# A change to a kernel

A Trainium2 kernel in raw Bass. Each change is traced through the code before it is run; then its result is given, and at the end why.

## The inputs

From the reference program:

~~~python
D_MODEL = 1024
BATCH = 1
SEQ = 1024
DEPTH = 1
DEC_BATCH = 8
DEC_SEQ = 4
PAST_LEN = 2048
PAGE_SIZE = 128
CONV_CH = 512
CONV_W = 31
N_HEADS = 8
HEAD_DIM = 64
N_KV = 2
Q_PER_KV = N_HEADS // N_KV
ROPE_DIM = HEAD_DIM // 4
ROPE_THETA = 500000.0
CMP_BLOCK = 64
SEL_BLOCK = CMP_BLOCK
N_SEL = 16
WINDOW = 512
WIN_BLOCK = 128
CMP_HID = 2 * HEAD_DIM
D_MIX = CONV_CH + N_HEADS * HEAD_DIM
COL_Q = N_HEADS * HEAD_DIM
COL_KV = 2 * N_KV * HEAD_DIM
COL_GATE = 3 * N_HEADS
D_IN = 2 * CONV_CH + COL_Q + 3 * COL_KV + COL_GATE
N_GROUPS = 4
EXPERTS_PER_GROUP = 8
N_EXPERTS = N_GROUPS * EXPERTS_PER_GROUP
TOP_K = 2
D_EXPERT = 512
MOE_CHUNK = 128
RMS_EPS = 1e-6
LN_EPS = 1e-5
NEG_INF = -1e30
ATT_SCALE = HEAD_DIM ** -0.5
kernel_name = 'hymba_conformer_nsa_hmoe_step'
~~~

The reference program's inputs, by name, type and shape:

~~~text
x_prompt: float32 [1, 1024, 1024]
x_sample: float32 [8, 4, 1024]
cache_cmp_kv: float32 [1, 160, 128, 2, 2, 64]
cache_sel_kv: float32 [1, 160, 128, 2, 2, 64]
state_win_kv: float32 [1, 8, 512, 2, 2, 64]
state_conv: float32 [1, 8, 30, 512]
page_table: int32 [8, 16]
ln1: float32 [1, 1024]
w_in: float32 [1, 1024, 2328]
conv_dw_w: float32 [1, 31, 512]
conv_dw_b: float32 [1, 512]
conv_ln_g: float32 [1, 512]
conv_ln_b: float32 [1, 512]
cmp_pos_emb: float32 [1, 64, 2, 64]
w_cmp_k1: float32 [1, 64, 64, 128]
w_cmp_k2: float32 [1, 128, 64]
w_cmp_v1: float32 [1, 64, 64, 128]
w_cmp_v2: float32 [1, 128, 64]
out_norm_conv: float32 [1, 512]
out_norm_att: float32 [1, 512]
w_out: float32 [1, 1024, 1024]
ln2: float32 [1, 1024]
w_router_group: float32 [1, 1024, 4]
w_router_expert: float32 [1, 1024, 32]
w_exp_gate: float32 [1, 32, 1024, 512]
w_exp_up: float32 [1, 32, 1024, 512]
w_exp_down: float32 [1, 32, 512, 1024]
ln_final: float32 [1024]
~~~

## The kernel

This version passes the check below. Parts that the changes do not touch are left out, as marked.

~~~python
from contextlib import ExitStack
import concourse.bass as bass
import numpy as np
from concourse import mybir
ALU = mybir.AluOpType
ACT = mybir.ActivationFunctionType
AX = mybir.AxisListType
F32 = mybir.dt.float32
I32 = mybir.dt.int32
U32 = mybir.dt.uint32
P = 128
D = 1024
SEQ = 1024
NB, NS = 8, 4
PAST = 2048
PAGE = 128
CH, TAPS = 512, 31
KV, R, HD = 2, 4, 64
# ... lines 19 to 22 left out
NQ = 8
TOKENS = SEQ + NB * NS
SCALE = HD ** -0.5
NEG = -1e30
CMP = 64
PBLK = SEQ // CMP
SBLK = PAST // CMP
NSEL = 16
PAGES = PAST // PAGE
HALF = 4 * PAGES
EXPERTS, GROUPS, DE = 32, 4, 512
ROUNDS = EXPERTS
COLS = 2 * ROUNDS
RMS_EPS, LN_EPS = 1e-6, 1e-5
def rows(t):
    return P if t < NQ else NB * NS
def const_table():
    parts, at = [], {}
    def put(name, a):
        full = np.zeros((P, a.shape[1]), np.float32)
        full[:a.shape[0]] = a
        at[name] = (sum(x.shape[1] for x in parts), a.shape[1])
        parts.append(full)
# ... lines 46 to 56 left out
    put("cmp_ok", valid.reshape(P, NQ * PBLK))
    put("eps", np.tile(np.array([[RMS_EPS, LN_EPS]]), (P, 1)))
    b4, g, r, t = p // 32, p // 16 % 2, p // 4 % 4, p % 4
    own = np.full((P, 2, NB, NS), NEG)
    for half in range(2):
        for i in range(P):
# ... lines 63 to 69 stand in the diff
    put("pick_token", pick.reshape(NB * NS, 2 * P))
    put("own_head", np.arange(8)[None, :] == (g * R + r)[:, None])
    put("rep_block", np.arange(PBLK)[:, None] == (p % PBLK)[None, :])
    put("before", p[:, None] < p[None, :])
    put("ones", np.ones((P, P)))
    put("down4", np.tile(GROUPS - np.arange(GROUPS), (P, 1)))
    put("down32", np.tile(EXPERTS - np.arange(EXPERTS), (P, 1)))
    put("token", (np.arange(TILES)[None, :] * P + p[:, None]).astype(np.float32))
    steps = 128.0 * np.arange(9)
    put("steps", np.tile(np.concatenate([steps, steps + 64.0]), (P, 1)))
    put("chunk", np.tile(np.arange(COLS, dtype=np.float32), (P, 1)))
    put("upper", (p[:, None] >= P // 2).astype(np.float32))
# ... lines 82 to 88 stand in the diff
    def __init__(self, eng, sem, count):
        self.eng, self.sem, self.count = eng, sem, count
    def __call__(self, ins):
        self.count[0] += 1
        ins.then_inc(self.sem, 1)
        self.eng.wait_ge(self.sem, self.count[0])
def build(nc, a):
    _, const_at, const_small = const_table()
    with ExitStack() as ctx:
# ... lines 98 to 101 left out
        ps = ctx.enter_context(nc.psum_tensor("ps", [P, 8, 512], F32))
# ... lines 103 to 106 left out
        def sem(name):
            if name not in semaphores:
                semaphores[name] = nc.alloc_semaphore(name)
            return semaphores[name]
# ... lines 111 to 114 left out
                pass
        top = [0]
        def take(n):
            top[0] += n
            return top[0] - n
        def flat(off, n):
# ... lines 121 to 127 stand in the diff
        A4 = take(5304)
        AQ = take(8192)
        AC = take(2000)
        def con(name, n=P):
            o, w = const_at[name]
            return CON[:n, o:o + w]
        ident = con("ident")
# ... lines 135 to 138 left out
        gates = stat(TILES * 24).rearrange("p (t c) -> p t c", c=24)
# ... lines 140 to 157 left out
        kcT_s = flat(AC, 256)
        vc_s = flat(AC + 256, 1024).rearrange("p (b n) -> p b n", b=NB)
        vc_p = flat(AC + 1296, 128)
        q_diag = flat(AC + 1424, 256).rearrange("p (b n) -> p b n", b=NB)
        kT_new = flat(AC + 1680, 64).rearrange("p (w n) -> p w n", w=2)
        v_new = flat(AC + 1744, 256).rearrange("p (w n) -> p w n", w=2)
        pages = flat(A1, 18688).rearrange("p (s n) -> p s n", n=256)
# ... lines 165 to 172 left out
        count = {k: [0] for k in ("dve", "act", "pool")}
# ... lines 174 to 181 left out
        left = [[(c, j) for j in range(TAPS)] for c in range(2)]
# ... lines 183 to 189 left out
        def page_places(eng, cache, first):
            return [eng.value_load(page_row[0:1, first + q:first + q + 1], min_val=0, max_val=cache.shape[0] - 1)
                    for q in range(PAGES)]
        def load_pages(eng, cache, places, into, event, part=slice(0, 256)):
            for q, place in enumerate(places):
                eng.dma_start(into(q), cache[bass.ds(place, 1)].rearrange("a p n -> (a p) n")[:, part])\
                   .then_inc(sem(event), 16)
# ... lines 197 to 271 left out
                def turn(t):
                    n = rows(t)
                    pe.wait_ge(sem("roped"), t + 1)
                    if t >= 1:
                        pe.wait_ge(sem("qk_copied"), t)
                        pe.wait_ge(sem("cmp_copied"), t)
                    s = p_sb[:n, t % 2, :]
                    for r in range(R):
                        pe.transpose(ps[:, 6, r * P:r * P + n], s[:, r * P:(r + 1) * P], ident[:n, :n])
                    for w in range(2):
                        o = 512 + 256 * (w + 1)
                        mm = pe.transpose(ps[:, 7, w * P:w * P + n], s[:, o:o + P], ident[:n, :n])
                    mm.then_inc(sem("qk_turned"), 1)
                    if t < NQ:
                        pe.wait_ge(sem("qk_copied"), t + 1)
                        pe.wait_ge(sem("doubled"), t + 1)
                        for o in range(0, 512, P):
                            mm = pe.transpose(ps[:, 6, o:o + P], xin[:, t % 2, o:o + P], ident)
                        mm.then_inc(sem("cmp_turned"), 1)
# ... lines 291 to 328 left out
                                   bias=con("eps")[:n, 0:1]).then_inc(sem("sd_ready"), 1)
# ... lines 330 to 417 left out
                chain = Chain(dve, sem("dve_chain"), count["dve"])
# ... lines 419 to 554 left out
        A2b = A2 + TILES * CH
# ... lines 556 to 576 left out
        with nc.Block() as block:
# ... lines 578 to 652 left out
                act.activation(csd, mv[:, :, 1], ACT.Sqrt, bias=con("eps")[:, 1:2]).then_inc(sem("conv_sd"), 1)
# ... lines 654 to 664 left out
                act.activation(csd, css, ACT.Sqrt, bias=con("eps")[:, 0:1]).then_inc(sem("conv_sd"), 1)
# ... lines 666 to 679 left out
            def _(dve):
                chain = Chain(dve, sem("dve_chain"), count["dve"])
# ... lines 682 to 716 left out
                dve.tensor_copy(kcT_s, ps[:, 0, 0:2 * P]).then_inc(sem("blocks_out"), 1)
                dve.wait_ge(sem("blocks_out"), 1)
            @block.gpsimd
            def _(pool):
# ... lines 721 to 734 left out
                pool.wait_ge(sem("conv_out"), 16 * (1 + NS))
        att = flat(A4, TILES * 512).rearrange("p (t n) -> p t n", n=512)
# ... lines 737 to 777 left out
        def turn_bank(kind, n):
            return (4, 5, 7)[turn_place[kind, n] % 3]
        def copier(c):
            h, o, _ = chunk_list[c]
            return "dve" if (h % 2 == 0) == (o > 0) else "act"
        def copied_by(engine, c):
# ... lines 784 to 790 stand in the diff
                for b in range(4):
                    load_pages(sp, a["cache_sel"], page_places(sp, a["cache_sel"], b * PAGES),
                               lambda q, b=b: pages[:, PAGES * b + q, :], f"sel_page{b}")
            @block.tensor
            def _(pe):
                def score_blocks(i):
# ... lines 797 to 802 left out
                def turn_blocks(i):
# ... lines 804 to 806 left out
                    pe.transpose(ps[:, 2, 0:P], cmp_s[:, i % 3, :], ident).then_inc(sem("cmp_p_turned"), 1)
                def block_values(i):
                    pe.wait_ge(sem("cmp_p_copied"), i + 1)
                    pe.wait_ge(sem("block_v_ready"), 1)
# ... lines 811 to 832 left out
                pe.wait_ge(sem("block_v_ready"), 1)
# ... lines 834 to 855 left out
                def turn(h):
                    m = keys(h // 2)
                    pe.wait_ge(sem("exp_done"), h + 1)
                    for c in range(first_chunk[h], first_chunk[h + 1]):
                        _, o, n = chunk_list[c]
                        bank_free("chunk", c)
                        for j in range(n):
                            mm = pe.transpose(ps[:, turn_bank("chunk", c), j * P:(j + 1) * P],
                                              probs_of(h, m)[:, (o + j) * P:(o + j + 1) * P], ident)
                        mm.then_inc(sem("turned"), 1)
                def values(p):
                    i, w, r = pairs[p]
                    first, m = span(i, w)
                    last = first_chunk[2 * p + 2] - 1
                    pe.wait_ge(sem("pT_act"), copied_by("act", last))
                    pe.wait_ge(sem("pT_dve"), copied_by("dve", last))
                    if r == 0 and p > 0:
                        pe.wait_ge(sem("out_copied"), p // R)
                    for j in range(m):
                        for g in range(KV):
                            mm = pe.matmul(ps[64 * g:64 * g + 64, 6, r * P:(r + 1) * P],
                                           vals[:, first + j, w, 64 * g:64 * g + 64],
                                           pT[:, (2 * p + g) % 3, j * P:(j + 1) * P],
                                           start=(j == 0), stop=(j == m - 1), tile_position=(0, 64 * g))
                    mm.then_inc(sem("valued"), 1)
# ... lines 881 to 900 left out
            def scores(p, g):
                b, m = score_bank(p, g), keys(p)
                return ps[:, b:b + 2, :].rearrange("p b n -> p (b n)")[:, 0:m * P]
            def copy_turned(eng, copy, name, h):
                for c in range(first_chunk[h], first_chunk[h + 1]):
                    if copier(c) == name:
                        _, o, n = chunk_list[c]
                        eng.wait_ge(sem("turned"), c + 1)
                        if h >= 3:
                            eng.wait_ge(sem("valued"), (h - 3) // 2 + 1)
                        copy(pT[:, h % 3, o * P:(o + n) * P], ps[:, turn_bank("chunk", c), 0:n * P])\
# ... lines 912 to 919 stand in the diff
                    if i < NQ:
                        act.wait_ge(sem("cmp_scored_dve"), i + 1)
                        act.activation(cmp_s[:, i % 3, :], cmp_s[:, i % 3, :], ACT.Exp).then_inc(sem("cmp_exp"), 1)
                    if 1 <= i <= NQ:
                        act.wait_ge(sem("cmp_p_turned"), i)
                        if i >= 3:
# ... lines 926 to 928 left out
                    if i >= 2:
                        act.wait_ge(sem("cmp_out"), i - 1)
                        b = out_bank(i - 2)
                        act.activation(att[:, i - 2, :].rearrange("p (g n) -> p g n", g=KV), ps[:, b:b + 2, 0:256],
                                       ACT.Copy).then_inc(sem("cmp_out_copied"), 1)
                def exp(h):
# ... lines 935 to 943 left out
                    act.activation(probs_of(h, m), scores(p, g), ACT.Exp, bias=neg_max[:, h % 4:h % 4 + 1],
                                   accum_out=sums[:, i % 2, w, R * g + r:R * g + r + 1]).then_inc(sem("exp_done"), 1)
                def copy_out(b):
# ... lines 947 to 949 left out
                    act.activation(outT, ps[:, 6, :], ACT.Copy).then_inc(sem("out_copied"), 1)
                def take(h):
                    copy_turned(act, lambda o, i: act.activation(o, i, ACT.Copy), "act", h)
# ... lines 953 to 964 left out
            def _(dve):
                chain = Chain(dve, sem("dve_chain"), count["dve"])
# ... lines 967 to 969 left out
                dve.tensor_tensor(block_v, ps[:, 5, :], own_block, ALU.mult).then_inc(sem("block_v_ready"), 1)
                def per_head(v):
                    return v.rearrange("p (h n) -> p h n", h=8)
                for i in range(NQ + 1):
# ... lines 974 to 987 left out
                    if i >= 1:
# ... lines 989 to 995 left out
                        if P * k < CMP - 1:
                            ok = con("cmp_ok")[:, PBLK * k:PBLK * k + PBLK].unsqueeze(1).to_broadcast([P, 8, PBLK])
                            ins = dve.tensor_tensor(s, s, ok, ALU.mult)
# ... lines 999 to 1014 left out
                def combine(i, w):
# ... lines 1016 to 1024 left out
                    dve.tensor_tensor(att[:, i, :], att[:, i, :], weighted, ALU.add).then_inc(sem("combined"), 1)
                    dve.wait_ge(sem("combined"), 2 * i + w + 1)
                def take(h):
                    copy_turned(dve, lambda o, i: dve.tensor_copy(o, i), "dve", h)
# ... lines 1029 to 1031 left out
                for p in range(PAIRS):
                    if p >= 6 and p % 4 == 2:
                        combine((p - 6) // 8, (p - 6) // 4 % 2)
                    take(2 * p)
                    for q in scored_at(p):
                        maximum(q)
                    take(2 * p + 1)
                combine(NQ - 1, WIN)
        win_pages = flat(AQ, 4096).rearrange("p (s n) -> p s n", n=256)
# ... lines 1041 to 1260 stand in the diff
        w_out = flat(A1, 8192).rearrange("p (k n) -> p k n", k=KT_)
        mixT = flat(A1 + 8192, 2048).rearrange("p (s k n) -> p s k n", s=2, k=KT_)
        xt = flat(A1 + 10240, 2048).rearrange("p (s n) -> p s n", s=2)
        h_sb = flat(A1 + 12288, 2048).rearrange("p (s n) -> p s n", s=2)
        hT = flat(A1 + 14336, 2048).rearrange("p (s k n) -> p s k n", s=2, k=KT_)
        w_router = flat(A1 + 16384, KT_ * 36).rearrange("p (k n) -> p k n", k=KT_)
# ... lines 1267 to 1269 left out
        with nc.Block() as block:
            @block.sync
            def _(sp):
# ... lines 1273 to 1294 left out
            def _(pe):
# ... lines 1296 to 1392 left out
                                   bias=con("eps")[:n, 0:1]).then_inc(sem("x_sd"), 1)
# ... lines 1394 to 1403 left out
                chain = Chain(dve, sem("dve_chain"), count["dve"])
# ... lines 1405 to 1474 left out
        E_, G_ = EXPERTS, GROUPS
# ... lines 1476 to 1491 left out
        both = flat(wide7 + 1152, 288).rearrange("p (t n) -> p t n", n=E_)
# ... lines 1493 to 1516 left out
        HF = P // 2
# ... lines 1518 to 1762 left out
                chain = Chain(dve, sem("dve_chain"), count["dve"])
# ... lines 1764 to 1900 left out
        YS = 3
# ... lines 1902 to 1927 left out
                chain = Chain(dve, sem("dve_chain"), count["dve"])
# ... lines 1929 to 2020 left out
~~~

## The check

Each version is built for the chip and then run in the instruction-level simulator with its race detector on. The run must end, and the outputs must be finite and agree with the reference within bounds. A version can fail by a data race, a semaphore race, a deadlock, NaN or inf, wrong values, a read of memory that it has not written, or a refusal by the build. The simulator fills memory that was never written with NaN and refuses most reads of bytes that still belong to an earlier tile. The race detector takes semaphore waits and drains, with what follows from them, as order. Queue order serves between TensorE's matmuls and transposes, except in the row-tile case below; on another engine it does not order a compute instruction's write after an earlier compute instruction's read, whatever the distance. It also counts as data races, when nothing orders them, two engines on one PSUM bank and 32-partition quadrant, reads included; two matmuls from different row tiles of one tiling mode into one bank and quadrant; and two Pool instructions in which different Q7 cores both read or both write the same 16 partitions, the cores being counted from each operand's start partition. A wait on an engine's compute instruction covers its earlier compute instructions. Most reads of SBUF or PSUM bytes last written under another tensor's name are refused, padding included.

## Change 1, to the kernel above

~~~diff
--- before.py
+++ after.py
@@ -63,7 +63,9 @@
             own[i, half, 4 * half + b4[i], :t[i] + 1] = 0.0
     put("own", own.reshape(P, 64))
     put("win", np.where(np.arange(512)[None, :] > t[:, None], 0.0, NEG))
-    put("same_query", (b4[:, None] == b4) & (g[:, None] == g) & (t[:, None] == t))
+    query = b4 * 8 + g * 4 + t
+    put("of_query", query[:, None] == np.arange(32)[None, :])
+    put("to_query", (p % 32)[:, None] == query[None, :])
     pick = np.zeros((NB * NS, 2, P))
     for half in range(2):
         pick[(4 * half + b4) * NS + t, half, p] = 1.0
@@ -82,7 +84,8 @@
     small = sum(x.shape[1] for x in parts)
     put("lane", np.tile(np.arange(P, dtype=np.float32), (P, 1)))
     n = np.arange(SBLK)
-    put("earlier", np.tile((n[None, :] < n[:, None]).reshape(1, -1), (P, 1)))
+    upto = 16 * (p // 64)[:, None, None] + np.arange(16)[None, :, None]
+    put("earlier", (n[None, None, :] < upto).reshape(P, 16 * SBLK))
     put("own_block", (p // PBLK)[:, None] == (np.arange(512) // HD)[None, :])
     return np.concatenate(parts, axis=1), at, small
 class Chain:
@@ -121,7 +124,7 @@
             return arena[:, off:off + n]
         CON = flat(take(const_small), const_small)
         gain = flat(take(2560), 2560)
-        small = flat(take(640), 640)
+        small = flat(take(512), 512)
         A2 = take(8448)
         A1 = take(18688)
         A3 = take(4656)
@@ -784,7 +787,10 @@
             return sum(copier(v) == engine for v in range(c + 1))
         def out_bank(i):
             return (3, 6)[i % 2]
-        last_values = flat(A1 + 16384, PAGES * P)
+        def early_keys(b, q):
+            if b == 0:
+                return flat(A1 + 16384 + P * q, P)
+            return gain[:, P * q:P * q + P] if q < 8 else gain[:, 1536 + P * (q - 8):1536 + P * (q - 7)]
         with nc.Block() as block:
             @block.sync
             def _(sp):
@@ -912,8 +918,11 @@
                             .then_inc(sem(f"pT_{name}"), 1)
             @block.gpsimd
             def _(pool):
-                load_pages(pool, a["cache_sel"], page_places(pool, a["cache_sel"], HALF + 3 * PAGES),
-                           lambda q: last_values[:, P * q:P * q + P], "sel_values3", slice(P, 2 * P))
+                for b in range(2):
+                    places = page_places(pool, a["cache_sel"], HALF + b * PAGES)
+                    if b == 1:
+                        pool.wait_ge(sem("block_v_ready"), 1)
+                    load_pages(pool, a["cache_sel"], places, lambda q: early_keys(b, q), f"sel_keys{b}", slice(0, P))
             @block.scalar
             def _(act):
                 for i in range(NQ + 2):
@@ -1041,220 +1050,327 @@
         spT = flat(AQ + 4096, 23 * P).rearrange("p (s n) -> p s n", n=P)
         att_sT = flat(AQ + 4096 + 23 * P, 128).rearrange("p (r n) -> p r n", r=R)
         sample_rows = flat(AQ + 4096 + 23 * P + 128, P)
-        s_sel = flat(A3, PAST + 32)
-        s_win = flat(A3 + 2080, 544)
-        s_cmp = flat(A3 + 2624, 32)
-        imp = flat(A3 + 2656, 32)
-        rank = flat(A3 + 2688, 32)
-        gate_tmp = flat(A3 + 2720, 24).rearrange("p (c h) -> p c h", c=3)
-        st5 = flat(A3 + 2744, 24)
-        earlier = flat(A2b, 1024).rearrange("p (i j) -> p i j", i=SBLK)
-        above = flat(A2b + 1024, 1024).rearrange("p (i j) -> p i j", i=SBLK)
-        equal = flat(A2b + 2048, 1024).rearrange("p (i j) -> p i j", i=SBLK)
+        s_sel = [flat(A3 + 2080 * half, PAST + 32) for half in range(2)]
+        spare_values = flat(A2b, 2048)
+        earlier, above, equal = (flat(A2b + 2048 + 512 * q, 512).rearrange("p (i j) -> p i j", i=16) for q in range(3))
+        s_win = [flat(AQ + 4096 + 23 * P + 256, 544), flat(A2b + 2560, 544)]
+        r5 = [A3 + 4160]
+        def tmp5(n):
+            r5[0] += n
+            return flat(r5[0] - n, n)
+        s_cmp = tmp5(64).rearrange("p (h n) -> p h n", h=2)
+        imp, itself, rank = tmp5(SBLK), tmp5(16), tmp5(16)
+        flags, mask = tmp5(64), tmp5(64).rearrange("p (h n) -> p h n", h=2)
+        gate_tmp, gate5 = tmp5(48).rearrange("p (h c n) -> p h c n", h=2, c=3), tmp5(6).rearrange("p (h c) -> p h c", h=2)
+        cmp_max, cmp_sum = tmp5(2), tmp5(2)
+        max5, sums5, weight5 = (tmp5(6).rearrange("p (h n) -> p h n", h=2) for _ in range(3))
+        forced = tmp5(1)
         OWN_SEL, OWN_WIN, CMP_T = 20, 21, 22
         att_g = gain[:, D:D + 512]
-        junk5 = flat(A2b + 3072, 512)
+        junk5 = s_sel[1][:, 0:512]
         att_ss, att_sd, att_rs = stat(TILES), stat(TILES), stat(TILES)
-        def last_pages(eng, event, part, batches, places=None):
-            for b in batches:
-                places = places or page_places(eng, a["cache_sel"], HALF + b * PAGES)
-                load_pages(eng, a["cache_sel"], places, lambda q: pages[:, PAGES * b + q, part], f"{event}{b}", part)
-                places = None
+        CMP_AT, OWN_AT = 0, 64
+        WIN_BANK, SMALL_BANK, RANK_BANK, ROW_BANK = 4, 5, 6, 7
+        OUT_BANK = (4, 5)
+        turned_to = (0, 1, 2, 3, 6, 7)
+        turned_copier = ("dve", "dve", "act", "act", "dve", "act")
+        def half_keys(half, b, c):
+            if half and b < 2:
+                return flat(A1 + 16384 + 512 * c, 512) if b == 0 else gain[:, (0, 512, 1536, 2048)[c]:][:, 0:512]
+            return pages[:, PAGES * b + 4 * c:PAGES * b + 4 * c + 4, 0:P]
+        def half_values(half, b, j):
+            if half and b < 2:
+                return pages[:, PAGES * b + j, 0:P]
+            if half and b == 2:
+                return spare_values[:, P * j:P * j + P]
+            return pages[:, PAGES * b + j, P:2 * P]
         with nc.Block() as block:
             @block.sync
             def _(sp):
+                sp.dma_start(win_pages, a["state_win_use"][0:16].rearrange("s p n -> p s n"))\
+                  .then_inc(sem("win_page"), 16)
                 o, w = const_at["earlier"]
                 sp.dma_start(earlier.rearrange("p i j -> p (i j)"), a["consts"][:, o:o + w])\
                   .then_inc(sem("earlier_in"), 16)
                 sp.dma_start(att_g, a["norm_att"].partition_broadcast(P)).then_inc(sem("att_gain_in"), 16)
-                sp.dma_start(win_pages, a["state_win_use"][0:16].rearrange("s p n -> p s n"))\
-                  .then_inc(sem("win_page"), 16)
-                sp.wait_ge(sem("s_scored"), 1)
+                places = page_places(sp, a["cache_sel"], HALF + 2 * PAGES)
+                sp.wait_ge(sem("s_scored"), 4)
+                load_pages(sp, a["cache_sel"], places, lambda q: pages[:, 2 * PAGES + q, 0:P], "sel_keys2", slice(0, P))
+                places = page_places(sp, a["cache_sel"], HALF)
+                sp.wait_ge(sem("s_win_scored"), 1)
                 sp.dma_start(win_pages[:, :, 0:P], a["state_win_use"][16:32, :, 0:P].rearrange("s p n -> p s n"))\
                   .then_inc(sem("win_page"), 16)
-                last_pages(sp, "sel_keys", slice(0, P), (0, 2))
+                load_pages(sp, a["cache_sel"], places, lambda q: pages[:, q, 0:P], "sel_values0", slice(P, 2 * P))
+                places = page_places(sp, a["cache_sel"], HALF + 3 * PAGES)
                 sp.wait_ge(sem("sampled"), 1)
                 sp.dma_start(win_pages[:, :, P:2 * P], a["state_win_use"][16:32, :, P:2 * P].rearrange("s p n -> p s n"))\
                   .then_inc(sem("win_values"), 16)
-                last_pages(sp, "sel_values", slice(P, 2 * P), (0,))
+                load_pages(sp, a["cache_sel"], places, lambda q: pages[:, 3 * PAGES + q, P:2 * P], "sel_values3",
+                           slice(P, 2 * P))
             @block.gpsimd
             def _(pool):
-                pool.wait_ge(sem("s_scored"), 1)
-                last_pages(pool, "sel_keys", slice(0, P), (1, 3))
-                pool.wait_ge(sem("sampled"), 1)
-                last_pages(pool, "sel_values", slice(P, 2 * P), (1,))
+                places = page_places(pool, a["cache_sel"], HALF + 3 * PAGES)
+                pool.wait_ge(sem("s_scored"), 4)
+                load_pages(pool, a["cache_sel"], places, lambda q: pages[:, 3 * PAGES + q, 0:P], "sel_keys3", slice(0, P))
+                places = page_places(pool, a["cache_sel"], HALF + 2 * PAGES)
+                load_pages(pool, a["cache_sel"], places, lambda q: spare_values[:, P * q:P * q + P], "sel_values2",
+                           slice(P, 2 * P))
+                places = page_places(pool, a["cache_sel"], HALF + PAGES)
+                load_pages(pool, a["cache_sel"], places, lambda q: pages[:, PAGES + q, 0:P], "sel_values1",
+                           slice(P, 2 * P))
             @block.tensor
             def _(pe):
-                def importance(half):
-                    pe.wait_ge(sem("s_cmp_normed"), half + 1)
-                    pe.wait_ge(sem("gates_taken"), half + 1)
-                    pe.matmul(ps[:, 7, 0:SBLK], con("same_query"), s_cmp, start=True, stop=True)\
-                      .then_inc(sem("importance"), 1)
-                for half in range(2):
+                def by_batch(half, bank, at, n, right, last=True):
+                    for b in range(4):
+                        mm = pe.matmul(ps[32 * b:32 * b + 32, bank, at:at + n], q_diag[:, 4 * half + b, :], right(b),
+                                       start=True, stop=True, tile_position=(0, 32 * b))
+                    return mm
+                def small_scores():
+                    for half in range(2):
+                        by_batch(half, SMALL_BANK, CMP_AT + 32 * half, 32,
+                                 lambda b: kcT_s[:, 32 * (4 * half + b):32 * (4 * half + b) + 32])
+                        for w in range(2):
+                            by_batch(half, SMALL_BANK, OWN_AT + 64 * half + 32 * w, 32, lambda b: kT_new[:, w, :])
+                    for half in range(2):
+                        mm = pe.matmul(ps[:, ROW_BANK, 24 * half:24 * half + 24],
+                                       con("pick_token", NB * NS)[:, P * half:P * half + P],
+                                       gates[:NB * NS, NQ, :], start=True, stop=True)
+                    mm.then_inc(sem("s_small"), 1)
+                def scores(half, c):
+                    if c == 0:
+                        for b in range(4):
+                            pe.wait_ge(sem(f"sel_keys{b}" if half else f"sel_page{b}"), 16 * PAGES)
                     if half:
-                        pe.wait_ge(sem("sample_out_copied"), 1)
-                    for b in range(4):
-                        q = q_diag[:, 4 * half + b, :]
-                        o = slice(32 * b, 32 * b + 32)
-                        n = 4 * half + b
-                        mm = pe.matmul(ps[o, 6, 0:SBLK], q, kcT_s[:, 32 * n:32 * n + 32], start=True, stop=True,
-                                       tile_position=(0, 32 * b))
-                    mm.then_inc(sem("s_cmp_scored"), 1)
-                    pe.matmul(ps[:, 7, 0:24], con("pick_token", NB * NS)[:, P * half:P * half + P],
-                              gates[:NB * NS, NQ, :], start=True, stop=True).then_inc(sem("gates_spread"), 1)
+                        pe.wait_ge(sem("s_masked"), 4)
+                    by_batch(half, c, 0, 512, lambda b: half_keys(half, b, c)).then_inc(sem("s_scored"), 1)
+                def win_scores(half):
+                    pe.wait_ge(sem("win_page"), 16 * (half + 1))
                     if half:
-                        importance(half)
-                    for b in range(4):
-                        pe.wait_ge(sem(f"sel_keys{b}" if half else f"sel_page{b}"), 16 * PAGES)
-                    pe.wait_ge(sem("win_page"), 16 * (half + 1))
-                    for c in range(4):
-                        for b in range(4):
-                            pe.matmul(ps[32 * b:32 * b + 32, c, :], q_diag[:, 4 * half + b, :],
-                                      pages[:, PAGES * b + 4 * c:PAGES * b + 4 * c + 4, 0:P],
-                                      start=True, stop=True, tile_position=(0, 32 * b))
-                    for b in range(4):
-                        pe.matmul(ps[32 * b:32 * b + 32, 5, :], q_diag[:, 4 * half + b, :],
-                                  win_pages[:, 4 * b:4 * b + 4, 0:P], start=True, stop=True,
-                                  tile_position=(0, 32 * b))
-                    for w in range(2):
-                        for b in range(4):
-                            mm = pe.matmul(ps[32 * b:32 * b + 32, 4, 32 * w:32 * w + 32], q_diag[:, 4 * half + b, :],
-                                           kT_new[:, w, :], start=True, stop=True, tile_position=(0, 32 * b))
-                    mm.then_inc(sem("s_scored"), 1)
-                    if not half:
-                        importance(half)
-                    pe.wait_ge(sem("s_probs"), half + 1)
-                    for j in range(PAGES):
-                        mm = pe.transpose(ps[:, j // 4, (j % 4) * P:(j % 4 + 1) * P], s_sel[:, j * P:(j + 1) * P], ident)
-                        if j % 4 == 3:
-                            mm.then_inc(sem("s_turned"), 1)
-                    for j in range(4):
-                        mm = pe.transpose(ps[:, 5, j * P:(j + 1) * P], s_win[:, j * P:(j + 1) * P], ident)
+                        pe.wait_ge(sem("combined_rows"), 1)
+                    by_batch(half, WIN_BANK, 0, 512, lambda b: win_pages[:, 4 * b:4 * b + 4, 0:P])\
+                        .then_inc(sem("s_win_scored"), 1)
+                def importance():
+                    pe.wait_ge(sem("s_cmp_normed"), 1)
+                    for part in range(2):
+                        for half in range(2):
+                            o = 64 * part + 32 * half
+                            mm = pe.matmul(ps[o:o + 32, RANK_BANK, 0:SBLK], con("of_query"), s_cmp[:, half, :],
+                                           start=True, stop=True, tile_position=(0, o))
+                    mm.then_inc(sem("importance"), 1)
+                def spread_flags():
+                    pe.wait_ge(sem("ranked"), 1)
+                    pe.matmul(ps[:, RANK_BANK, 64:128], con("to_query"), flags, start=True, stop=True)\
+                      .then_inc(sem("flags_spread"), 1)
+                def turn(half, n):
+                    if n < 4:
+                        pe.wait_ge(sem("s_exp"), 3 * half + n // 2 + 1)
+                        for j in range(4):
+                            mm = pe.transpose(ps[:, turned_to[n], j * P:(j + 1) * P],
+                                              s_sel[half][:, (4 * n + j) * P:(4 * n + j + 1) * P], ident)
+                    elif n == 4:
+                        pe.wait_ge(sem("s_exp"), 3 * half + 3)
+                        for j in range(4):
+                            mm = pe.transpose(ps[:, turned_to[n], j * P:(j + 1) * P], s_win[half][:, j * P:(j + 1) * P],
+                                              ident)
+                    else:
+                        if half:
+                            pe.wait_ge(sem("sample_out_copied"), 1)
+                        pe.transpose(ps[:32, turned_to[n], 0:P], s_sel[half][:, PAST:PAST + 32], ident)
+                        pe.transpose(ps[:32, turned_to[n], P:2 * P], s_win[half][:, 512:544], ident)
+                        mm = pe.transpose(ps[:32, turned_to[n], 2 * P:3 * P], s_cmp[:, half, :], ident)
                     mm.then_inc(sem("s_turned"), 1)
-                    pe.transpose(ps[:32, 4, 0:P], s_sel[:, PAST:PAST + 32], ident)
-                    pe.transpose(ps[:32, 4, P:2 * P], s_win[:, 512:544], ident)
-                    pe.transpose(ps[:32, 4, 2 * P:3 * P], s_cmp, ident).then_inc(sem("s_turned"), 1)
-                    pe.wait_ge(sem("sT_act"), 3 * (half + 1))
-                    pe.wait_ge(sem("sT_dve"), 3 * (half + 1))
-                    if half:
-                        pe.wait_ge(sem("win_values"), 16)
-                        for b in range(4):
-                            pe.wait_ge(sem(f"sel_values{b}"), 16 * PAGES)
-                    terms = [(spT[:32, OWN_SEL], lambda b: v_new[:32, 0, :]), (spT[:32, OWN_WIN], lambda b: v_new[:32, 1, :]),
-                             (spT[:32, CMP_T], lambda b: vc_s[:SBLK, 4 * half + b, :])]
-                    for j in range(PAGES):
-                        terms.append((spT[:, j], lambda b, j=j: last_values[:, P * j:P * j + P] if half and b == 3
-                                      else pages[:, PAGES * b + j, P:2 * P]))
-                    for j in range(4):
-                        terms.append((spT[:, PAGES + j], lambda b, j=j: win_pages[:, 4 * b + j, P:2 * P]))
+                def turned_copied(half, n):
+                    name = turned_copier[n]
+                    pe.wait_ge(sem(f"sT_{name}"), 3 * half + turned_copier[:n + 1].count(name))
+                def values(half, at, terms):
                     for k, (left, right) in enumerate(terms):
                         for b in range(4):
                             o = slice(32 * b, 32 * b + 32)
-                            mm = pe.matmul(ps[o, 6, 0:P], left[:, o], right(b), start=(k == 0),
+                            mm = pe.matmul(ps[o, OUT_BANK[half], at:at + P], left[:, o], right(b), start=(k == 0),
                                            stop=(k == len(terms) - 1), tile_position=(0, 32 * b))
-                    mm.then_inc(sem("sampled"), 1)
-                    pe.wait_ge(sem("sampled_copied"), half + 1)
-                    pe.transpose(ps[:, 7, 0:P], sample_rows, ident).then_inc(sem("sampled_turned"), 1)
+                    return mm
+                def sel_values(half):
+                    pe.wait_ge(sem("s_win_masked"), half + 1)
+                    for n in range(6):
+                        turned_copied(half, n)
+                    if half:
+                        for b in range(4):
+                            pe.wait_ge(sem(f"sel_values{b}"), 16 * PAGES)
+                        pe.wait_ge(sem("win_values"), 16)
+                    terms = [(spT[:, j], lambda b, j=j: half_values(half, b, j)) for j in range(PAGES)]
+                    values(half, 0, terms + [(spT[:32, OWN_SEL], lambda b: v_new[:32, 0, :])])
+                    terms = [(spT[:, PAGES + j], lambda b, j=j: win_pages[:, 4 * b + j, P:2 * P]) for j in range(4)]
+                    values(half, P, terms + [(spT[:32, OWN_WIN], lambda b: v_new[:32, 1, :])])
+                    values(half, 2 * P, [(spT[:32, CMP_T], lambda b: vc_s[:SBLK, 4 * half + b, :])])\
+                        .then_inc(sem("sampled"), 1)
+                def turn_rows(half):
+                    pe.wait_ge(sem("combined_rows"), half + 1)
+                    pe.transpose(ps[:, ROW_BANK, 0:P], sample_rows, ident).then_inc(sem("sampled_turned"), 1)
+                small_scores()
+                scores(0, 0)
+                scores(0, 1)
+                importance()
+                scores(0, 2)
+                scores(0, 3)
+                spread_flags()
+                win_scores(0)
+                pe.wait_ge(sem("mask_ready"), 1)
+                for n in range(6):
+                    turn(0, n)
+                sel_values(0)
+                for c in range(4):
+                    scores(1, c)
+                turn_rows(0)
+                win_scores(1)
+                for n in range(6):
+                    turn(1, n)
+                sel_values(1)
+                turn_rows(1)
                 pe.wait_ge(sem("sample_out_copied"), 2)
                 for r in range(R):
-                    mm = pe.transpose(ps[:32, 7, r * P:(r + 1) * P], att_sT[:, r, :], ident)
+                    mm = pe.transpose(ps[:32, ROW_BANK, r * P:(r + 1) * P], att_sT[:, r, :], ident)
                 mm.then_inc(sem("sample_turned"), 1)
+            def copy_turned_half(eng, copy, name, half):
+                for n in range(6):
+                    if turned_copier[n] == name:
+                        eng.wait_ge(sem("s_turned"), 6 * half + n + 1)
+                        bank = ps[:, turned_to[n], :].rearrange("p (s n) -> p s n", n=P)
+                        if n == 5:
+                            ins = copy(spT[:32, OWN_SEL:OWN_SEL + 3, :], bank[:32, 0:3])
+                        else:
+                            ins = copy(spT[:, 4 * n:4 * n + 4, :], bank)
+                        ins.then_inc(sem(f"sT_{name}"), 1)
             @block.scalar
             def _(act):
                 chain = Chain(act, sem("act_chain"), count["act"])
+                act.wait_ge(sem("s_cmp_max"), 1)
+                for half in range(2):
+                    act.activation(s_cmp[:, half, :], ps[:, SMALL_BANK, CMP_AT + 32 * half:CMP_AT + 32 * half + 32],
+                                   ACT.Exp, bias=cmp_max[:, half:half + 1], accum_out=cmp_sum[:, half:half + 1])\
+                       .then_inc(sem("s_cmp_exp"), 1)
                 act.wait_ge(sem("att_ss_set"), 1)
                 for t in range(NQ):
                     chain(act.activation(junk5, att[:, t, :], ACT.Square, scale=512 ** -0.5,
                                          accum_out=att_ss[:, t:t + 1]))
                 act.activation(att_sd[:, 0:NQ], att_ss[:, 0:NQ], ACT.Sqrt, bias=con("eps")[:, 0:1])\
                    .then_inc(sem("att_sd"), 1)
+                act.activation(forced, con("eps")[:, 0:1], ACT.Exp)
                 for half in range(2):
-                    act.wait_ge(sem("s_cmp_max"), half + 1)
-                    act.activation(s_cmp, ps[:, 6, 0:SBLK], ACT.Exp, bias=st5[:, 0:1], accum_out=st5[:, 3:4])\
-                       .then_inc(sem("s_cmp_exp"), 1)
-                    if half:
-                        act.wait_ge(sem("sampled"), 1)
-                        last_pages(act, "sel_values", slice(P, 2 * P), (2,))
-                    act.wait_ge(sem("s_max"), half + 1)
-                    act.activation(s_win, s_win, ACT.Exp, bias=st5[:, 2:3], accum_out=st5[:, 5:6])
-                    act.activation(s_sel, s_sel, ACT.Exp, bias=st5[:, 1:2], accum_out=st5[:, 4:5])\
-                       .then_inc(sem("s_exp"), 1)
-                    for n, bank in ((0, 0), (2, 2), (4, 5)):
-                        act.wait_ge(sem("s_turned"), 6 * half + n + 1)
-                        o = PAGES if bank == 5 else 4 * bank
-                        act.activation(spT[:, o:o + 4, :], ps[:, bank, :].rearrange("p (s n) -> p s n", n=P),
-                                       ACT.Copy).then_inc(sem("sT_act"), 1)
+                    act.wait_ge(sem("s_sel_max"), half + 1)
+                    for n, o in enumerate((slice(0, 1024), slice(1024, PAST + 32))):
+                        act.activation(s_sel[half][:, o], s_sel[half][:, o], ACT.Exp, bias=max5[:, half, 0:1],
+                                       accum_out=sums5[:, half, n:n + 1]).then_inc(sem("s_exp"), 1)
+                    act.wait_ge(sem("s_win_masked"), half + 1)
+                    act.activation(s_win[half], s_win[half], ACT.Exp, bias=max5[:, half, 1:2],
+                                   accum_out=sums5[:, half, 2:3]).then_inc(sem("s_exp"), 1)
+                    copy_turned_half(act, lambda o, i: act.activation(o, i, ACT.Copy), "act", half)
                 act.wait_ge(sem("sample_turned"), 1)
                 act.activation(att[:32, NQ, :].rearrange("p (g r d) -> p r g d", g=KV, r=R),
-                               ps[:32, 7, :].rearrange("p (r g d) -> p r g d", r=R, g=KV), ACT.Copy)\
+                               ps[:32, ROW_BANK, :].rearrange("p (r g d) -> p r g d", r=R, g=KV), ACT.Copy)\
                    .then_inc(sem("att_done"), 1)
             @block.vector
             def _(dve):
                 chain = Chain(dve, sem("dve_chain"), count["dve"])
                 dve.memset(att_ss, 1.0).then_inc(sem("att_ss_set"), 1)
+                dve.memset(flags, 0.0)
+                small_ps = ps[:, SMALL_BANK, :]
+                dve.wait_ge(sem("s_small"), 1)
+                dve.tensor_reduce(cmp_max, small_ps[:, CMP_AT:CMP_AT + 64].rearrange("p (h n) -> p h n", h=2), AX.X,
+                                  ALU.max, negate=True).then_inc(sem("s_cmp_max"), 1)
+                own_head = con("own_head").unsqueeze(1).to_broadcast([P, 3, 8])
+                for half in range(2):
+                    ins = dve.tensor_tensor(gate_tmp[:, half], ps[:, ROW_BANK, 24 * half:24 * half + 24]
+                                            .rearrange("p (n c) -> p c n", c=3), own_head, ALU.mult)
+                chain(ins)
+                dve.tensor_reduce(gate5, gate_tmp, AX.X, ALU.add)
+                dve.wait_ge(sem("s_cmp_exp"), 2)
+                chain(dve.reciprocal(cmp_sum, cmp_sum))
+                dve.tensor_tensor(s_cmp, s_cmp, cmp_sum.unsqueeze(2).to_broadcast([P, 2, SBLK]), ALU.mult)\
+                   .then_inc(sem("s_cmp_normed"), 1)
+                dve.wait_ge(sem("importance"), 1)
+                for part in range(2):
+                    o = slice(64 * part, 64 * part + 64)
+                    dve.tensor_copy(itself[o], ps[o, RANK_BANK, 16 * part:16 * part + 16])
+                chain(dve.tensor_copy(imp, ps[:, RANK_BANK, 0:SBLK]))
+                other = imp.unsqueeze(1).to_broadcast([P, 16, SBLK])
+                this = itself.unsqueeze(2).to_broadcast([P, 16, SBLK])
+                dve.tensor_tensor(above, other, this, ALU.is_gt)
+                chain(dve.tensor_tensor(equal, other, this, ALU.is_equal))
                 dve.wait_ge(sem("earlier_in"), 16)
-                for half in range(2):
-                    dve.wait_ge(sem("s_cmp_scored"), half + 1)
-                    dve.tensor_reduce(st5[:, 0:1], ps[:, 6, 0:SBLK], AX.X, ALU.max, negate=True)\
-                       .then_inc(sem("s_cmp_max"), 1)
-                    dve.wait_ge(sem("gates_spread"), half + 1)
-                    chain(dve.tensor_tensor(gate_tmp, ps[:, 7, 0:24].rearrange("p (h c) -> p c h", c=3),
-                                            con("own_head").unsqueeze(1).to_broadcast([P, 3, 8]), ALU.mult))
-                    dve.tensor_reduce(st5[:, 6:9], gate_tmp, AX.X, ALU.add).then_inc(sem("gates_taken"), 1)
-                    dve.wait_ge(sem("s_cmp_exp"), half + 1)
-                    chain(dve.reciprocal(st5[:, 9:10], st5[:, 3:4]))
-                    dve.tensor_scalar(s_cmp, s_cmp, st5[:, 9:10], None, ALU.mult).then_inc(sem("s_cmp_normed"), 1)
-                    dve.wait_ge(sem("importance"), half + 1)
-                    dve.tensor_scalar(s_cmp, s_cmp, st5[:, 6:7], None, ALU.mult)
-                    chain(dve.tensor_copy(imp, ps[:, 7, 0:SBLK]))
-                    other = imp.unsqueeze(1).to_broadcast([P, SBLK, SBLK])
-                    itself = imp.unsqueeze(2).to_broadcast([P, SBLK, SBLK])
-                    chain(dve.tensor_tensor(above, other, itself, ALU.is_gt))
-                    chain(dve.tensor_tensor(equal, other, itself, ALU.is_equal))
-                    chain(dve.tensor_tensor(equal, equal, earlier, ALU.mult))
-                    chain(dve.tensor_tensor(above, above, equal, ALU.add))
-                    chain(dve.tensor_reduce(rank, above, AX.X, ALU.add))
-                    chain(dve.tensor_scalar(rank, rank, float(NSEL), NEG, ALU.is_ge, ALU.mult))
-                    if half:
-                        dve.wait_ge(sem("att_gain_in"), 16)
-                        dve.wait_ge(sem("att_sd"), 1)
-                        chain(dve.reciprocal(att_rs[:, 0:NQ], att_sd[:, 0:NQ]))
-                        for t in range(NQ):
-                            dve.scalar_tensor_tensor(att[:, t, :], att[:, t, :], att_rs[:, t:t + 1], att_g, ALU.mult, ALU.mult)\
-                               .then_inc(sem("att_normed"), 1)
-                        dve.wait_ge(sem("att_normed"), NQ)
-                    dve.wait_ge(sem("s_scored"), half + 1)
+                chain(dve.tensor_tensor(equal, equal, earlier, ALU.mult))
+                chain(dve.tensor_tensor(above, above, equal, ALU.add))
+                chain(dve.tensor_reduce(rank, above, AX.X, ALU.add))
+                for part in range(2):
+                    for half in range(2):
+                        o = slice(64 * part + 32 * half, 64 * part + 32 * half + 32)
+                        ins = dve.tensor_scalar(flags[o, 32 * half + 16 * part:32 * half + 16 * part + 16], rank[o],
+                                                float(NSEL), NEG, ALU.is_ge, ALU.mult)
+                ins.then_inc(sem("ranked"), 1)
+                dve.wait_ge(sem("flags_spread"), 1)
+                dve.tensor_copy(mask, ps[:, RANK_BANK, 64:128].rearrange("p (h n) -> p h n", h=2))\
+                   .then_inc(sem("mask_ready"), 1)
+                dve.wait_ge(sem("mask_ready"), 1)
+                def mask_scores(half):
+                    own = con("own")[:, 32 * half:32 * half + 32]
+                    at = OWN_AT + 64 * half
                     for c in range(4):
-                        chosen = rank[:, 8 * c:8 * c + 8].unsqueeze(2).to_broadcast([P, 8, CMP])
-                        dve.tensor_tensor(s_sel[:, 512 * c:512 * c + 512].rearrange("p (b n) -> p b n", b=8),
-                                          ps[:, c, :].rearrange("p (b n) -> p b n", b=8), chosen, ALU.add)
-                    own = con("own")[:, 32 * half:32 * half + 32]
-                    dve.tensor_tensor(s_sel[:, PAST:PAST + 32], ps[:, 4, 0:32], own, ALU.add)
-                    dve.tensor_tensor(s_win[:, 512:544], ps[:, 4, 32:64], own, ALU.add)
-                    chain(dve.tensor_tensor(s_win[:, 0:512], ps[:, 5, :], con("win"), ALU.add))
-                    dve.tensor_reduce(st5[:, 2:3], s_win, AX.X, ALU.max, negate=True)
-                    dve.tensor_reduce(st5[:, 1:2], s_sel, AX.X, ALU.max, negate=True).then_inc(sem("s_max"), 1)
-                    dve.wait_ge(sem("s_exp"), half + 1)
-                    chain(dve.reciprocal(st5[:, 10:12], st5[:, 4:6]))
-                    chain(dve.tensor_tensor(st5[:, 12:14], st5[:, 10:12], st5[:, 7:9], ALU.mult))
-                    dve.tensor_scalar(s_win, s_win, st5[:, 13:14], None, ALU.mult)
-                    dve.tensor_scalar(s_sel, s_sel, st5[:, 12:13], None, ALU.mult).then_inc(sem("s_probs"), 1)
-                    for n, bank in ((1, 1), (3, 3)):
-                        dve.wait_ge(sem("s_turned"), 6 * half + n + 1)
-                        dve.tensor_copy(spT[:, 4 * bank:4 * bank + 4, :],
-                                        ps[:, bank, :].rearrange("p (s n) -> p s n", n=P)).then_inc(sem("sT_dve"), 1)
-                    dve.wait_ge(sem("s_turned"), 6 * half + 6)
-                    dve.tensor_copy(spT[:32, OWN_SEL:OWN_SEL + 3, :],
-                                    ps[:32, 4, 0:3 * P].rearrange("p (s n) -> p s n", n=P)).then_inc(sem("sT_dve"), 1)
+                        dve.wait_ge(sem("s_scored"), 4 * half + c + 1)
+                        chosen = mask[:, half, 8 * c:8 * c + 8].unsqueeze(2).to_broadcast([P, 8, CMP])
+                        dve.tensor_tensor(s_sel[half][:, 512 * c:512 * c + 512].rearrange("p (b n) -> p b n", b=8),
+                                          ps[:, c, :].rearrange("p (b n) -> p b n", b=8), chosen, ALU.add)\
+                           .then_inc(sem("s_masked"), 1)
+                    dve.tensor_tensor(s_win[half][:, 512:544], small_ps[:, at + 32:at + 64], own, ALU.add)
+                    chain(dve.tensor_tensor(s_sel[half][:, PAST:PAST + 32], small_ps[:, at:at + 32], own, ALU.add))
+                    dve.wait_ge(sem("s_masked"), 4 * half + 4)
+                    dve.tensor_reduce(max5[:, half, 0:1], s_sel[half], AX.X, ALU.max, negate=True)\
+                       .then_inc(sem("s_sel_max"), 1)
+                    dve.wait_ge(sem("s_win_scored"), half + 1)
+                    chain(dve.tensor_tensor(s_win[half][:, 0:512], ps[:, WIN_BANK, :], con("win"), ALU.add))
+                    dve.tensor_reduce(max5[:, half, 1:2], s_win[half], AX.X, ALU.max, negate=True)\
+                       .then_inc(sem("s_win_masked"), 1)
+                def weights(half):
+                    w = weight5[:, half]
+                    dve.wait_ge(sem("s_exp"), 3 * half + 3)
+                    dve.tensor_copy(w[:, 2:3], gate5[:, half, 0:1])
+                    chain(dve.tensor_tensor(w[:, 0:1], sums5[:, half, 0:1], sums5[:, half, 1:2], ALU.add))
+                    dve.reciprocal(w[:, 1:2], sums5[:, half, 2:3])
+                    chain(dve.reciprocal(w[:, 0:1], w[:, 0:1]))
+                    chain(dve.tensor_tensor(w[:, 0:2], w[:, 0:2], gate5[:, half, 1:3], ALU.mult))
+                def combine_rows(half):
+                    bank, w = ps[:, OUT_BANK[half], :], weight5[:, half]
                     dve.wait_ge(sem("sampled"), half + 1)
-                    dve.tensor_copy(sample_rows, ps[:, 6, 0:P]).then_inc(sem("sampled_copied"), 1)
+                    chain(dve.tensor_scalar(sample_rows, bank[:, 0:P], w[:, 0:1], None, ALU.mult))
+                    for n in (1, 2):
+                        ins = dve.scalar_tensor_tensor(sample_rows, bank[:, n * P:n * P + P], w[:, n:n + 1], sample_rows,
+                                                       ALU.mult, ALU.add)
+                        if n == 1:
+                            chain(ins)
+                    ins.then_inc(sem("combined_rows"), 1)
+                def place_rows(half):
                     dve.wait_ge(sem("sampled_turned"), half + 1)
                     for g in range(KV):
-                        src = ps[64 * g:64 * g + 64, 7, 0:P].rearrange("p (b g r s) -> p g r b s", b=4, g=KV, r=R)
+                        src = ps[64 * g:64 * g + 64, ROW_BANK, 0:P].rearrange("p (b g r s) -> p g r b s", b=4, g=KV, r=R)
                         ins = dve.tensor_copy(
                             att_sT[64 * g:64 * g + 64, :, 16 * half:16 * half + 16].rearrange(
                                 "p r (b s) -> p r b s", b=4), src[:, g])
                     ins.then_inc(sem("sample_out_copied"), 1)
+                mask_scores(0)
+                copy_turned_half(dve, lambda o, i: dve.tensor_copy(o, i), "dve", 0)
+                weights(0)
+                dve.wait_ge(sem("att_gain_in"), 16)
+                dve.wait_ge(sem("att_sd"), 1)
+                chain(dve.reciprocal(att_rs[:, 0:NQ], att_sd[:, 0:NQ]))
+                for t in range(NQ):
+                    dve.scalar_tensor_tensor(att[:, t, :], att[:, t, :], att_rs[:, t:t + 1], att_g, ALU.mult, ALU.mult)\
+                       .then_inc(sem("att_normed"), 1)
+                dve.wait_ge(sem("att_normed"), NQ)
+                combine_rows(0)
+                mask_scores(1)
+                place_rows(0)
+                copy_turned_half(dve, lambda o, i: dve.tensor_copy(o, i), "dve", 1)
+                weights(1)
+                combine_rows(1)
+                place_rows(1)
         reuse_semaphores()
         x_res = flat(AQ, TILES * D).rearrange("p (t n) -> p t n", n=D)
         ln2_g, final_g = gain[:, 0:D], gain[:, D + 512:2 * D + 512]
~~~

### Trace

1. Hunks in diff order.
 - Constants: `same_query` (128 wide) goes. `of_query` [128,32] and `to_query` [128,128] come. `earlier` shrinks from 1024 to 512 columns, beyond `small`.
 - Arena: `small` goes from 640 to 512.
 - Attention block: `early_keys` replaces `last_values`. Pool loads `sel_keys0` into A1+16384 and `sel_keys1` into `gain`, in place of `sel_values3`.
 - Sample block: new buffers in A3, A2b and AQ, banks 0-7 reassigned, and all five engine programs rewritten.

2. Space. `const_small` grows 32 and `small` falls 128, a net of -96 columns, so the arena cannot overflow from this. Do the `stat` users fit 512? Most are left out, so no total can be formed.
 In A3, two `s_sel` take 4160. The `tmp5` pieces are 64+32+16+16+64+64+48+6+2+2+6+6+6+1 = 333, ending at 4493 of 4656.
 In AQ, `sample_rows` ends at 4096+2944+256 = 7296 and `s_win[0]` ends at 7840 of 8192.
 In A2b there are 8448-4608 = 3840 columns. `spare_values` takes 0-2048, the three rank arrays 2048-3584, and `s_win[1]` 2560-3104. All are in range.

3. Constants by value. `query = b4*8+g*4+t` runs 0..31, and `of_query` sums the four r rows of a query. `importance()` puts half h in rows 64*part+32*h. `itself` takes columns 0:16 on rows 0-63 and 16:32 on rows 64-127.
 `earlier` has upto = 16*(p//64)+i, matching those block indices; its width 512 equals the destination.
 `flags` rows o fill only columns 32*half+16*part, the rest being zero from the memset. `to_query` sums the four rows with k%32 = query, so each column receives one nonzero contributor, 0 or -1e30. The mask is finite and lands under the right half. Slices start at 0, 32, 64 and 96, on the same partitions for input and output.

4. Early loads. Pages q 0..7 go to gain 0..1023 and 8..15 to 1536..2559; `att_g` holds 1024..1535. `half_keys` reads offsets 0, 512, 1536, 2048 for c = 0..3, which agrees. Does something still use `gain` in the attention block? The printed readers show none by name, and `pool.wait_ge(sem("block_v_ready"), 1)` covers the `own_block` read if that lies there. Its placement is in left-out lines. A1+16384..18432 was already a Pool load target in this block. The lambda over `b` is used within its iteration.

5. Page replacement. `s_scored` reaches 4 after `scores(0,3)`, so the key halves of all 64 pages are free. Then `sel_keys2/3` and `sel_values1` overwrite key halves and `sel_values2` fills `spare_values`. `sel_values0` follows `s_win_scored`, still after those scores. `sel_values3` overwrites value halves, after `sampled` 1. `half_values` names the same places: 0 and 1 in key halves, 2 spare, 3 in value halves. PE waits 256 on each keys and values semaphore. The second `win_page` load starts after `s_win_scored` 1, which PE issues only after 16 had arrived, so the wait for 16 is not ambiguous.

6. Softmax of blocks. PE finishes banks 5 and 7, then `s_small`. DVE reads bank 5, and ACT reads it only after `s_cmp_max`. DVE's gate reads use bank 7. Could DVE read bank 5 beside ACT? Its next bank-5 read is in `mask_scores(0)`, after `s_cmp_exp` 2. `gate5` is reduced without a chain, but the following `chain(dve.reciprocal(...))` covers it. The normalising multiply waits on that chain too.

7. Ranking. Bank 6 columns 0:32 are read by copies ending in a chain. PE writes 64:128 only after `ranked`. `above` is covered by the chain on `equal`. `flags` was memset unchained, but several chains lie before the partial writes. PE enters `turn(0,4)` on bank 6 after `mask_ready` 1, when the mask copy is done.

8. Half 0 turns. `s_sel_max` follows all four masks, so banks 0-3 are free. `turn` n=0,1 wait `s_exp` 1 (columns 0-1023), n=2,3 wait 2, n=4 waits 3. n=5 reads the own tail, covered by 2 and 3. Copiers give three increments per engine, and `turned_copied` for n=5 asks ACT 3, for n=4 DVE 3. No count is missing.

9. Values. Bank 4 serves the window scores and then half 0's outputs. `sel_values(0)` waits `s_win_masked` 1, after DVE's read. The three column ranges run one group after another, so a later `start` clears bits of a finished sum only. `win_scores(1)` waits `combined_rows` 1 before rewriting bank 4. Half 1 uses bank 5 after `s_win_masked` 2, past the last `small_ps` read. Weights w0, w1, w2 are selected, window and compressed, matching columns 0, P, 2P and `gate5` order (compressed, selected, window).

10. Half 1 reuse. `scores(1,c)` overwrites banks 0-3 after all half-0 copies were waited for. `spT` is overwritten only after `s_turned` 7 or later, issued behind `sel_values(0)`; the Trainium skill's TensorE page says matmuls complete in program order. `sample_rows` is rewritten after `sampled` 2, past `turn_rows(0)`. Bank 7: `turn(1,5)` waits `sample_out_copied` 1, and `turn_rows(1)` comes after ACT's copy of it.

11. `junk5` is `s_sel[1][:, 0:512]`. Does ACT's scratch race with the half-1 mask? DVE waits `att_sd` 1 before normalising and before `mask_scores(1)`; the squares are all chained before that. `s_win[1]` overlies `above` and the start of `equal`, last read by the chained rank reduce and by the chained add before it. `forced` has no reader.

12. DVE dependencies. In `weights`, the sum is chained, and the window reciprocal is covered by the next chained reciprocal. The multiply is chained before use. In `combine_rows`, n=1 is chained before n=2 reads `sample_rows`; n=2 signals PE. The own-score adds and masks are awaited before the maximum.

13. Is there a cycle? DVE reaches `combine_rows(0)` after `att_sd`, while PE needs only its earlier copies for `sampled` 1. DVE then sits in `mask_scores(1)` until `s_win_scored` 2; PE gets there through `combined_rows` 1, already given. PE stops at `turn(1,5)` for `place_rows(0)`, which DVE runs before its half-1 copies, and its `sampled_turned` 1 is already out. ACT's exps wait for the maxima, its copies for PE's `s_turned`. The tail `sampled_turned` 2 follows `combined_rows` 2. The chain ends.

14. Weighing. No certain fault is found. The riskiest new access is the early load of keys into `gain`, with its `block_v_ready` wait as the visible guard; the unseen `stat` total under 512 is the second risk. The bank reuse on 4, 5, 6 and 7 is closed by `combined_rows`, `s_win_masked`, `mask_ready` and `sample_out_copied`. The forecast is that the version passes.

Verdict before the run: it passes the check (chance of passing: 80 in 100).

### Result

The version passed the check. It also gave the right result on a Trainium2 chip.

## Why change 1 passed

A near version failed with a data race:

~~~text
PsumBankConflict: PSUM bank conflict (core 0): Activation READ(ps) and the earlier DVE READ(ps) both use PSUM bank 5, partitions 0-31, and nothing orders them: the earlier instruction is DVE instruction #919 and engine Activation is only synchronized with DVE instructions through #917.
Prior Instruction I-11135 : DVE TensorTensor out=[dt.float32@arena_set+36818:[[52884, 128], [1, 24]]] in=[dt.float32@ps_set+2648:[[4096, 128], [1, 3], [3, 8]], dt.float32@arena_set+1650:[[52884, 128], [0, 3], [1, 8]]] op=AluOpType.mult  update:S[dve_chain]++1
[cut]
~~~

From that version to this one:

~~~diff
--- before.py
+++ after.py
@@ -1070,5 +1070,5 @@
         junk5 = s_sel[1][:, 0:512]
         att_ss, att_sd, att_rs = stat(TILES), stat(TILES), stat(TILES)
-        CMP_AT, GATE_AT, OWN_AT = 0, 64, 112
+        CMP_AT, OWN_AT = 0, 64
         WIN_BANK, SMALL_BANK, RANK_BANK, ROW_BANK = 4, 5, 6, 7
         OUT_BANK = (4, 5)
@@ -1133,5 +1133,5 @@
                             by_batch(half, SMALL_BANK, OWN_AT + 64 * half + 32 * w, 32, lambda b: kT_new[:, w, :])
                     for half in range(2):
-                        mm = pe.matmul(ps[:, SMALL_BANK, GATE_AT + 24 * half:GATE_AT + 24 * half + 24],
+                        mm = pe.matmul(ps[:, ROW_BANK, 24 * half:24 * half + 24],
                                        con("pick_token", NB * NS)[:, P * half:P * half + P],
                                        gates[:NB * NS, NQ, :], start=True, stop=True)
@@ -1280,5 +1280,5 @@
                 own_head = con("own_head").unsqueeze(1).to_broadcast([P, 3, 8])
                 for half in range(2):
-                    ins = dve.tensor_tensor(gate_tmp[:, half], small_ps[:, GATE_AT + 24 * half:GATE_AT + 24 * half + 24]
+                    ins = dve.tensor_tensor(gate_tmp[:, half], ps[:, ROW_BANK, 24 * half:24 * half + 24]
                                             .rearrange("p (n c) -> p c n", c=3), own_head, ALU.mult)
                 chain(ins)
~~~

The weakest place is the stretch after `s_cmp_max`. There ACT runs `act.activation(s_cmp[:, half, :], ps[:, SMALL_BANK, ...` on bank 5 while DVE goes on to the gate products. `s_cmp_max` is raised by the `tensor_reduce` that comes before those products, so ACT's wait covers nothing after it.

In the near version the products read `small_ps[:, GATE_AT + 24 * half:...`, also bank 5. The message's offset 2648 is 5·512 + 64 + 24, the half 1 product. It names that product #919 and says ACT is synchronized with DVE only through #917, so #917 is the reduction by count.

The deciding rule is in the message and in the Trainium skill's PSUM page: two engines on one bank and 32-partition quadrant must be ordered, even if both only read. Disjoint columns do not help.

Here the matmul writes, and DVE reads, `ps[:, ROW_BANK, 24 * half:24 * half + 24]`, bank 7. DVE's next read of bank 5 is in `mask_scores(0)`, behind `dve.wait_ge(sem("s_cmp_exp"), 2)`. Bank 7 is next written by `turn(0, 5)`, behind `mask_ready`, which DVE raises after `chain(ins)`. The fault therefore leaves bank 5 and does not reappear in bank 7. This version also gave the right result on the chip.

The trace in hindsight. The forecast was right. Step 6 decided it: "DVE's gate reads use bank 7", and DVE's next bank-5 read follows `s_cmp_exp` 2. That is the exact pair the near version got wrong. Recounted: `tmp5` pieces 333, A3 end 4493 of 4656, `s_win[0]` end 7840 of 8192, three copies per engine per half. Step 2's doubt about the `stat` total under 512 and step 4's about other users of `gain` rested on left-out lines; the passing run settles both for this version.

To carry over. When small results of different consumers are packed into one PSUM bank, check each reader pair on different engines for a wait that covers the later instructions too: a semaphore raised by one read does not cover the next reads of that bank on the same engine.
